# A change to a kernel

A Trainium2 kernel in raw Bass. Each change is traced through the code before it is run; then its result is given, and at the end why.

## The inputs

From the reference program:

~~~python
D_MODEL = 1024
BATCH = 1
SEQ = 256
DEPTH = 2
HEAD_DIM = 64
N_HEADS_A = 8
N_HEADS_B = 8
N_KV_B = 2
GQA_GROUP = N_HEADS_B // N_KV_B
DILATED_BRANCHES = ((128, 1), (512, 4), (2048, 16))
SWA_WINDOW = 128
BLK = 128
ROPE_THETA = 10000.0
D_FF = 3584
N_EXPERTS = 8
TOP_K = 2
RMS_EPS = 1e-5
WIDTH_A = N_HEADS_A * HEAD_DIM
WIDTH_B = N_HEADS_B * HEAD_DIM
KV_WIDTH_B = N_KV_B * HEAD_DIM
MIX_WIDTH = WIDTH_A + WIDTH_B
IN_SIZES = (WIDTH_A, WIDTH_A, WIDTH_A, WIDTH_B, KV_WIDTH_B, KV_WIDTH_B)
IN_WIDTH = sum(IN_SIZES)
IN_SPLITS = tuple(int(c) for c in np.cumsum(IN_SIZES)[:-1])
N_DENSE = (DEPTH + 1) // 2
N_MOE = DEPTH // 2
DEPTH_2 = 1
CTX_LEN = 256
GRID_W = 64
N_HEADS = 8
D_ATTN = N_HEADS * 2 * HEAD_DIM
D_HYENA = D_MODEL
SHORT_CONV = 3
FILTER_EMB = 33
FILTER_ORDER = 64
DECAY_TARGET = 1e-2
FAST_DECAY_PCT = 0.3
SLOW_DECAY_PCT = 1.5
D_FF_2 = 2816
Q_BLOCK = 128
N_MOD = 9
N_PROJ = 3 * D_HYENA + 3 * D_ATTN + 2 * D_MODEL
EPS = 1e-6
_drawn_inputs = setup_inputs
def setup_inputs(seed=0):
    out = dict(first_inputs(seed))
    for name, value in second_inputs(seed + 1).items():
        if name != "x":
            out[name + "_2"] = value
    return out
def setup_inputs(seed=0):
    import zlib
    import numpy as np
    out = dict(_drawn_inputs(seed))
    spreads = {}
    factors = {'mix_norm_a': 3.757,
     'mix_norm_b': 3.913,
     'sinks': 4.783,
     'ffn_norm': 3.191,
     'final_norm': 2.795,
     'b_ada_2': 3.733,
     'norm_g_2': 4.8,
     'hy_conv_b_2': 36.881,
     'filt_b1_2': 4.479,
     'filt_b2_2': 4.377,
     'filt_b3_2': 3.135,
     'filt_freq_2': 8.0,
     'lambda_k1_2': 24.632,
     'subln_g_2': 64.0,
     'lambda_q2_2': 3.835,
     'lambda_k2_2': 6.613}
    for name, (base, spread) in spreads.items():
        noise = np.random.default_rng([zlib.crc32(name.encode()), seed]).standard_normal(out[name].shape)
        drawn = base * np.exp(spread * noise) if base else spread * noise
        out[name] = jnp.asarray(drawn.astype(out[name].dtype))
    for name, factor in factors.items():
        out[name] = (out[name] * factor).astype(out[name].dtype)
    return out
~~~

## The kernel

This version passes the check below. Parts that the changes do not touch are left out, as marked.

~~~python
import math
from contextlib import ExitStack
import numpy as np
import concourse.bass as bass
from concourse import mybir
F32 = mybir.dt.float32
F32R = mybir.dt.float32r
I32 = mybir.dt.int32
U32 = mybir.dt.uint32
ALU = mybir.AluOpType
ACT = mybir.ActivationFunctionType
X = mybir.AxisListType.X
P = 128
# ... lines 14 to 38 left out
def shape_constants():
    L = SEQ
    parts = {}
    parts["ident"] = np.eye(P)
# ... lines 43 to 76 left out
    ph = freq * (t[:P, None] + 0.5)
# ... lines 78 to 103 left out
def build(nc, t, out, AT1, N1, AT2, N2):
    ctx = ExitStack()
    with ctx:
# ... lines 107 to 159 left out
        with nc.sbuf_tensor("arena", [P, AR_N], F32) as arena:
# ... lines 161 to 172 left out
        def ar(off, *shape):
            n = int(np.prod(shape))
            assert off + n <= AR_N, (off, n)
            v = arena[:, off:off + n]
            if len(shape) == 1:
                return v
            if len(shape) == 2:
                return v.rearrange("p (a b) -> p a b", a=shape[0])
            return v.rearrange("p (a b c) -> p a b c", a=shape[0], b=shape[1])
        vec_row = arow[:, :, :].rearrange("p w n -> p (w n)")
        qkT = ar(0, 14, SEQ)
        S = [ar(3584, 4, 384), ar(5120, 4, 384)]
        PT = ar(6656, 4, 384)
        qkv = ar(13072, TILES, QKV)
        kdup = ar(17680, TILES, 2 * P)
# ... lines 188 to 199 left out
        xgT = ar(0, KC, P)
        ye = ar(1024, D)
        sel = ar(2048, TILES, P)
        returned = hT[:, :, :].rearrange("p k n -> p (k n)"), ar(0, TILES * D)
        chosen = ar(2816, TILES, NE)
        xrow = xn[:, 0, :]
        blank = ar(18192, 256)
        sgW, hhW = (hT[:, k:k + 4, :].rearrange("p k n -> p (k n)").rearrange("p (t n) -> p t n", t=TILES) for k in (0, 4))
        KF = ar(0, 4, D)
        folds = [ar(4096, 4, SEQ), xn[:, 1, :].rearrange("p (c n) -> p c n", c=4)]
        c2 = ar(5120, N2)
        H0 = 5120 + N2
        hs, hd, ha = ar(H0, TILES, D), ar(H0 + 2048, TILES, D), ar(H0 + 4096, TILES, D)
        flt = ar(H0 + 6144, 1024)
        decay = ar(H0 + 6144 + 1024, D)
        H0 -= D
        x0T, uT = ar(H0, KC, SEQ), ar(H0 + 2048, KC, SEQ)
        utok = ar(H0 + 4096, TILES, D)
        Y = ar(H0 + 6144, 4, D)
        assert H0 + 6144 + 4096 <= AR_N
        YH = ar(0, TILES, D)
        V2 = ar(2048, 4, D)
        qT2 = ar(6144 + 256, KC, SEQ)
# ... lines 223 to 230 stand in the diff
        split_h = [hcTR, hTR]
        split_c = [xnR[:, :, :].rearrange("p t n -> p (t n)").rearrange("p (k n) -> p k n", k=KC), hcTR]
        split_x = [xs[:, 1, :, :], hTR]
        x_tok = ar(0, TILES, D)
        Kc, Vc = gateG[:, 0:2, :], cs
        YD = ar(2048, TILES, D)
        def late_dst(nm, tt, n):
            v, c = (YH, n) if nm == "hyo" else (qraw, n) if nm == "q2" else (kraw, n) if n < 2 else (V2, n - 2)
# ... lines 239 to 243 left out
        def qk_dst(i):
            c = 2 * (i % 4)
            return kT2[:, c:c + 2, SEQ:2 * SEQ] if i < 4 else qT2[:, c:c + 2, :] if i < 8 else kT2[:, c:c + 2, 0:SEQ]
        ps = ctx.enter_context(nc.psum_tensor("ps", [P, 8, 512], F32))
# ... lines 248 to 253 left out
        ident = k1("ident")
# ... lines 255 to 269 left out
        pj_act, pj_dve = sem("pj_act"), sem("pj_dve")
# ... lines 271 to 276 left out
        rope_ready, qt_tp, qt_act, qt_dve = (sem(n) for n in ("rope_ready", "qt_tp", "qt_act", "qt_dve"))
# ... lines 278 to 295 left out
        a, b, s, f, ja, jd, q, xc = 0, 0, 0, 0, 0, 0, 0, 0
        ph = {}
        A_LANDED, TILES_THROUGH, landed, through = [], [], [[0, 0], [0, 0]], 0
# ... lines 299 to 307 left out
        def proj(name, nb, tiles=2, by="both", split=False):
            nonlocal ja, jd, q
            ph[name] = dict(a=a, nb=nb, ja=ja, jd=jd, td=through, tiles=tiles, by=by, q=q, name=name)
            q += nb if split else 0
            take(nb, 1, tiles)
            ja += {"both": nb * tiles // 2, "act": nb * tiles}.get(by, 0)
            jd += {"both": nb * tiles // 2, "dve": nb * tiles}.get(by, 0)
# ... lines 315 to 347 left out
        proj("hyo", 2, split=True)
        proj("gt2", 4, by="act", split=True)
        proj("dao", 2, by="dve", split=True)
        proj("wo", 2, by="post", split=True)
        TILES_THROUGH[ph["wo"]["a"]] += 1
        ffn("ff1", NB2)
        NORMS = ["ff0c", "mixc", "mixx"]
        LATE = [(nm, n) for nm, nb in (("z", 6), ("q2", 2), ("kv2", 4), ("hyo", 2), ("gt2", 4), ("dao", 2), ("wo", 2)) for n in range(nb)]
# ... lines 356 to 361 stand in the diff
        call = {n: i for i, n in enumerate(NORMS)}
        XR = {n: i + 1 for i, n in enumerate(["out0", "dense", "out1", "moe", "final", "ff0c", "ff0x"])}
        SQ = {n: i + 1 for i, n in enumerate(["ff0c", "final", "ff0c_out", "mixc", "ff0x_out", "mixx"])}
        PN, at = {}, dict(std=0, xn=0, tp=0, hi=0, lo=0)
        for nm in ("attn0", "mix0", "ffn0", "attn1", "mix1", "ffn1", "ff0x", "ff1"):
# ... lines 367 to 421 left out
        def emptied(p, i, u, tt):
            T = p["tiles"]
            if p["by"] == "both":
                return (pj_act, i * T + (T // 2 * u + tt // 2 + 1 + p["ja"])) if tt % 2 == 0 else (pj_dve, i * T + (T // 2 * u + tt // 2 + 1 + p["jd"]))
            if p["by"] == "act":
                return pj_act, i * (2 * T) + (T * u + tt + 1 + p["ja"])
            return pj_dve, i * (2 * T) + (T * u + tt + 1 + p["jd"])
# ... lines 429 to 438 left out
        def _(sp):
# ... lines 440 to 463 left out
                def A(n, i, u):
                    a0 = p["a"] + u
                    for h in range(2):
                        if isinstance(i, int) and i == 0 and a0 - 2 not in SPLIT:
                            half_free(a0, h)
                        else:
                            sp.wait_ge(A_split, e * (2 * nb) + i * 4 + (2 * (p["q"] + u) - 3 + h))
                        sl = slice(4 * h, 4 * h + 4)
                        sp.dma_start(ringA[:, a0 % 2, sl, 0:FB], w2d(wg)[:, sl, bass.ds(n * FB, FB)]).then_inc(A_full[a0 % 2][h], 16)
                        sp.dma_start(ringA[:, a0 % 2, sl, FB:BW], w2d(wu)[:, sl, bass.ds(n * FB, FB)]).then_inc(A_full[a0 % 2][h], 16)
# ... lines 474 to 504 left out
                def A(e, i, u):
                    a0 = p["a"] + u
                    for h in range(2):
                        if isinstance(e, int) and e == 0 and isinstance(i, int) and i == 0:
                            half_free(a0, h)
                        else:
                            sp.wait_ge(A_split, e * (2 * nb) + i * 4 + (2 * (p["q"] + u) - 3 + h))
                        sl = slice(4 * h, 4 * h + 4)
                        sp.dma_start(ringA[:, a0 % 2, sl, :], w2d((wg, wu)[u](e))[:, sl, bass.ds(i * BW, BW)]).then_inc(A_full[a0 % 2][h], 16)
# ... lines 514 to 614 left out
            load_proj(ph["hyo"], t["w_hy_out_2"])
            load_proj(ph["gt2"], t["w_in_2"], 6 * D)
# ... lines 617 to 627 left out
        def _(pe):
            mm = nc.tensor.matmul
            tr = nc.tensor.transpose
            LOW_ROWS_LAST, LOW_WEIGHTS_LAST = ((0, 0), (0, 1), (1, 0)), ((0, 0), (1, 0), (0, 1))
            def idle_products(n):
                for _ in range(n):
                    mm(ps[:, 0, :], ident, c1[:, 0:BW], start=True, stop=True)
            def norm(c):
                for k in range(KC):
# ... lines 637 to 641 left out
                    if k == 2 and c == call["mixx"]:
                        pe.wait_ge(pj_act, ph["kvc"]["ja"] + 2)
                    for tt in range(TILES):
                        last = tr(ps[:, norm_bank(k), tt * P:(tt + 1) * P], xn[:, tt, k * P:(k + 1) * P], ident)
# ... lines 646 to 649 left out
            def turn_rows(nm, tt, hf):
                p = PN[nm]
                pe.wait_ge(pn_xn, p["xn"] + (2 * hf + tt if p["mixed"] else tt) + 1)
                for j in range(4):
                    last = tr(ps[:, rows_bank(nm, tt, hf), j * P:(j + 1) * P], tokens(nm)[:, tt, (4 * hf + j) * P:(4 * hf + j + 1) * P], ident)
# ... lines 655 to 659 left out
            def project_split(p, nm, after):
                nb, T = p["nb"], p["tiles"]
                if p["ja"]:
                    pe.wait_ge(pj_act, p["ja"])
                    pe.wait_ge(pj_dve, p["jd"])
# ... lines 665 to 688 left out
            def project(p, lhs, bank=lambda u, tt: 4 + 2 * u + tt, last_cols=BW, between=None):
                nb, T = p["nb"], p["tiles"]
                if p["ja"]:
                    pe.wait_ge(pj_act, p["ja"])
                    pe.wait_ge(pj_dve, p["jd"])
# ... lines 694 to 964 left out
            def heads(l):
# ... lines 966 to 970 left out
                def turn_heads(c):
                    pe.wait_ge(rope_ready, 3 * l + (1 if c < 8 else 2 if c < 12 else 3))
                    before = c // 2 - 1 if c < 8 else 3 if c < 10 else c // 2
                    if c >= 4:
                        pe.wait_ge(qt_act if c % 2 == 0 else qt_dve, 7 * l + before)
# ... lines 976 to 978 left out
                    last.then_inc(qt_tp, 1)
                def scores(g):
                    gi = 4 * l + g
                    if gi:
                        pe.wait_ge(nm_ready, gi)
                    for j in range(4):
                        cq, ck, o, _ = head(4 * g + j)
                        mm(ps[:, 4 + j, 0:P], qkT[o:o + HD, cq, 0:P], qkT[o:o + HD, ck, 0:P], start=True, stop=True)
                        last = mm(ps[:, 4 + j, P:384], qkT[o:o + HD, cq, P:SEQ], qkT[o:o + HD, ck, :], start=True, stop=True)
                    last.then_inc(sc_done, 1)
                def turn_weights(g, js):
                    gi = 4 * l + g
                    pe.wait_ge(e_ready, gi + 1)
                    for j in js:
                        if 4 * gi + j >= 2:
                            pe.wait_ge(pt_act if j % 2 == 0 else pt_dve, 2 * gi + j // 2)
                        for q in range(3):
                            last = tr(ps[:, 2 + j % 2, q * P:(q + 1) * P], S[g % 2][:, j, q * P:(q + 1) * P], ident)
# ... lines 997 to 1017 left out
                pe.wait_ge(qt_act, 7 * l + 4)
                pe.wait_ge(qt_dve, 7 * l + 4)
                scores(0)
# ... lines 1021 to 1025 left out
                scores(1)
                spreads(0)
                mods(1)
                pe.wait_ge(qt_act, 7 * (l + 1))
                pe.wait_ge(qt_dve, 7 * (l + 1))
                for g in range(4):
# ... lines 1032 to 1043 left out
                    if g < 2:
                        scores(g + 2)
# ... lines 1046 to 1056 left out
            for g in range(3):
                r = VROWS[g]
                last = tr(ps[:, 7, g * P:g * P + r], vst[0:r, g, :], ident[0:r, 0:r])
            last.then_inc(vt_done, 1)
            for l in range(2):
# ... lines 1062 to 1073 left out
                for _ in range(0 if l else 16):
                    tr(ps[:, 6, 0:P], ident, ident)
# ... lines 1076 to 1126 left out
            def context_tile(q):
                p, tt = ph["kvc"], q % 2
                a0 = p["a"] + q // 2
                if q >= 2:
                    pe.wait_ge(pj_act, p["ja"] + q - 1)
# ... lines 1132 to 1153 left out
            pe.wait_ge(pj_act, ph["kvc"]["ja"])
# ... lines 1155 to 1204 left out
            def turn_u(half):
                for tt in range(TILES):
                    for c in range(4):
                        last = tr(ps[:, 2 * (2 - half) + tt, c * P:(c + 1) * P], folds[half][:, c, tt * P:(tt + 1) * P], ident)
# ... lines 1209 to 1247 left out
            def late(nm, n, h, lhs, low=None):
                p, base = ph[nm], ph["q2"]
                weights_high(p, n, h)
                for tt in range(TILES):
                    before = {("q2", 1): (ut_copied, 4), ("kv2", 0): (pj_dve, base["jd"] + 2) if tt else (pj_act, base["ja"] + 2), ("kv2", 1): (y_ready, 2),
                              ("kv2", 2): (i_used, 4), ("kv2", 3): (pj_dve, base["jd"] + 3) if tt else (pj_act, base["ja"] + 3), ("hyo", 0): (i_used, KC),
                              ("hyo", 1): (pj_dve, base["jd"] + 4) if tt else (pj_act, base["ja"] + 4), ("q2", 0): (z_used, 22)}[nm, n]
# ... lines 1255 to 1269 left out
            pe.wait_ge(pj_act, ph["q2"]["ja"] + 1)
            pe.wait_ge(pj_dve, ph["q2"]["jd"] + 1)
# ... lines 1272 to 1280 left out
                    late("kv2", n, h, split_h)
            for n in range(2):
                for h in range(2):
                    if n == 0:
                        pe.wait_ge(u_high, 4 * (h + 1))
# ... lines 1286 to 1305 stand in the diff
                    pe.wait_ge(s2_exp, n - 1)
# ... lines 1307 to 1312 stand in the diff
                if half == 0 and tile >= 2:
                    pe.wait_ge(pj_act, p["ja"] + tile - 1)
                if tt == 0:
                    weights_high(p, tile // 2, half)
                m = products(p, tile // 2, half, ps[:, bank, :], tt, split_h)
                if half:
                    m.then_inc(tile_done, 1)
# ... lines 1320 to 1330 stand in the diff
                last.then_inc(s2_tp, 1)
                if n + 2 < NU:
                    scores(n + 2)
                pe.wait_ge(s2_pt, n + 1)
                if n:
                    pe.wait_ge(s2_o, n)
                for q in range(4):
                    last = mm(ps[:, 0, 0:P], PT2[:, n % 2, q * P:(q + 1) * P], (V2 if q < 2 else Vc)[:, q % 2, h * P:(h + 1) * P], start=q == 0, stop=q == 3)
                last.then_inc(s2_pv, 1)
            def turn_out(src, at, hf):
                for tt in range(TILES):
                    if at == 0:
                        pe.wait_ge(o_scaled, 2 * hf + tt + 1)
                    for j in range(4):
                        last = tr(ps[:, ot_bank(at, hf, tt), j * P:(j + 1) * P], src[:, tt, (4 * hf + j) * P:(4 * hf + j + 1) * P], ident)
# ... lines 1346 to 1348 left out
            for n in range(2):
                for h in range(2):
                    weights_high(p, n, h)
                    for tt in range(TILES):
                        if n == 0 and h == 0 and tt == 1:
                            pe.wait_ge(s2_o, NU)
                            pe.wait_ge(pj_act, ph["gt2"]["ja"] + 8)
# ... lines 1356 to 1366 left out
            free, p = p["jd"], ph["wo"]
            for n, h, tt in ((0, 0, 0), (0, 0, 1), (0, 1, 0), (1, 0, 0), (1, 1, 0), (0, 1, 1), (1, 0, 1), (1, 1, 1)):
# ... lines 1369 to 1372 left out
                if h == 0:
                    pe.wait_ge(pj_dve, free + 2 * n + tt + 1)
# ... lines 1375 to 1443 left out
        def _(act):
# ... lines 1445 to 1465 left out
            def chunks(c, scale, bias, dst, parts=False):
                for k in range(0, KC, 2):
                    act.wait_ge(nt_tp, 8 * c + k + 1)
                    kw = {} if bias is None else dict(bias=bias(k))
                    A(dst[:, k, :], ps[:, norm_bank(k), 0:SEQ], ACT.Copy if bias is None else ACT.Identity, scale=scale(k), **kw).then_inc(nt_act, 1)
                    if parts and k % 4 == 2:
# ... lines 1472 to 1474 left out
                        A(xs[:, 0, 4 * h:4 * h + 4, :], dst[:, 4 * h:4 * h + 4, :], ACT.Copy).then_inc(xs_high, 1)
# ... lines 1476 to 1483 left out
            def rows_high(nm, tt, hf, scale):
                p = PN[nm]
                act.wait_ge(pn_tp, p["tp"] + rows_at(nm, tt, hf) + 1)
                for j in range(4):
                    k = 4 * hf + j
                    dst = hT[:, k, tt * P:(tt + 1) * P] if p["plain"] else xs[:, 0, k, tt * P:(tt + 1) * P]
                    last = A(dst, ps[:, rows_bank(nm, tt, hf), j * P:(j + 1) * P], ACT.Copy, scale=scale(k))
                last.then_inc(pn_hi, 1)
            def late_high(p, n, h):
                a0 = p["a"] + n
                if not (p["name"] == "wo" and n == 1):
                    act.wait_ge(*((tile_done, TILES_THROUGH[a0 - 1]) if h else (A_lo_free, a0)))
                weight_high(p, n, h)
            def weight_high(p, n, h):
# ... lines 1498 to 1500 left out
                A(high(p["name"], n, h)[:, :, 0:cols], ringA[:, a0 % 2, 4 * h:4 * h + 4, 0:cols], ACT.Copy).then_inc(A_high, 1)
            def copy_out(p, dst, func=ACT.Copy, last_cols=BW, bank=lambda u, tt: 4 + 2 * u + tt, straight=True):
                nb, T = p["nb"], p["tiles"]
                for n, i, u in pairs(act, nb, straight=straight):
                    cols = last_cols if nb % 2 and isinstance(n, int) and n == nb - 1 else BW
                    for tt in range(0, T, 2 if p["by"] == "both" else 1):
                        act.wait_ge(tile_done, i * (2 * T) + (u * T + tt + 1 + p["td"]))
                        A(dst(tt, n, cols), ps[:, bank(u, tt), 0:cols], func).then_inc(pj_act, 1)
            def A_parts(p, e, i, u, h, fresh=False):
# ... lines 1510 to 1516 left out
                A(As[:, h, 0, :, :], ringA[:, (p["a"] + u) % 2, 4 * h:4 * h + 4, :], ACT.Copy).then_inc(A_high, 1)
            def x_parts(src, c, high=xs_high):
# ... lines 1519 to 1523 left out
                for h in range(2):
                    A(xs[:, 0, 4 * h:4 * h + 4, :], src[:, 4 * h:4 * h + 4, :], ACT.Copy).then_inc(high, 1)
            def feed(p, T, e=0, ahead=False, head=1, leads=True, drains=True, before=None, within=None, split_rows=None, early=False):
                nb = p["nb"]
                def hidden(i, u):
                    for tt in range(T):
# ... lines 1530 to 1533 left out
                        A(hds[:, tt if T == 2 else u, 0, :, :].rearrange("p a b -> p (a b)"), ps[:, 2 + tt, 0:FB], ACT.Copy).then_inc(hd_high, 2 // T)
                def body(i, u, last):
# ... lines 1536 to 1541 left out
                    nxt = (i + 1, 0) if u else (i, 1)
                    lead = early and isinstance(i, int) and i == 0 and u == 0
                    if lead:
                        act.wait_ge(A_full[(p["a"] + 1) % 2][0], A_LANDED[p["a"] + 1])
                        A(Bs[:, :, 0, :], by_rows(ringA[:, (p["a"] + 1) % 2, 0:4, :]), ACT.Copy).then_inc(A_high, 1)
                    elif not last or ahead:
                        A_parts(p, e, *nxt, 0)
# ... lines 1549 to 1551 left out
                    if last and drains:
                        act.wait_ge(B_full[b0 % 2], e * (8 * nb) + i * 16 + 16 * (b0 // 2 + 1))
                        A(down_home(p, b0)[0], ringB[:, b0 % 2, :, :], ACT.Copy).then_inc(B_high, 1)
# ... lines 1555 to 1560 left out
                    if not last or ahead:
                        A_parts(p, e, *nxt, 1)
# ... lines 1563 to 1573 left out
                    A(Bs[:, :, 0, :], ringB[:, b0 % 2, :, :], ACT.Copy).then_inc(B_high, 1)
                blocks(act, nb, body, head)
            def spread_row(n, bank=1):
                m, half = n // 2, n % 2
                for q in range(UNITS[n]):
                    act.wait_ge(spread, units_before(n) + q + 1)
                    if m in COL_OF:
                        A(modT[:, COL_OF[m], 4 * half:4 * half + 4, :], ps[:, bank, 0:8].rearrange("p (k w) -> p k w", w=2), ACT.Copy).then_inc(spread_copied, 1)
                    else:
                        A(gateG[:, GATE_OF[m][q][0], half * BW:(half + 1) * BW], ps[:, bank if bank == 1 else bank + q, :], ACT.Copy).then_inc(spread_copied, 1)
            def modulation(n, bank=1):
# ... lines 1585 to 1587 left out
                A(arow[:, n % 2, :], ps[:, bank, :], ACT.Copy).then_inc(row_copied, 1)
            def unit_high(e, i, u, h):
# ... lines 1590 to 1595 left out
                A(As[:, h, 0, :, :], ringA[:, (p["a"] + u) % 2, 4 * h:4 * h + 4, :], ACT.Copy).then_inc(A_high, 1)
            def part_high(e, i, u, T, bank=2):
                p = ph["moe"]
                for tt in range(T):
# ... lines 1600 to 1603 left out
                    A(hds[:, u if T == 1 else tt, 0, :, :].rearrange("p a b -> p (a b)"), ps[:, bank if T == 1 else tt, 0:FB], ACT.Copy).then_inc(hd_high, 2 // T)
            def pair_high(e, i):
# ... lines 1606 to 1610 left out
                A(hds[:, :, 0, :, :], ps[:, 2, :].rearrange("p (u q c) -> p u q c", u=2, q=2), ACT.Copy).then_inc(hd_high, 4)
# ... lines 1612 to 1619 left out
            def down_high(e, i, u, dst=None, back=1):
# ... lines 1621 to 1626 left out
                A(Bs[:, :, 0, :] if dst is None else dst, ringB[:, b0 % 2, :, :], ACT.Copy).then_inc(B_high, 1)
            def all_tokens(e):
                def body(i, u, last):
                    nxt = (i + 1, 0) if u else (i, 1)
# ... lines 1631 to 1640 left out
            def context_high(h):
                act.wait_ge(nt_act, 4 * (call["ff0c"] + 1))
                act.wait_ge(nt_dve, 4 * (call["ff0c"] + 1))
                A(split_c[0][:, 4 * h:4 * h + 4, :], hcT[:, 4 * h:4 * h + 4, :], ACT.Copy).then_inc(xs_high, 1)
            def rows_part(e, h):
                act.wait_ge(xg_ready, 2 * e + (h + 1))
                A(xgs[:, 0, 4 * h:4 * h + 4, :], xgT[:, 4 * h:4 * h + 4, :], ACT.Copy).then_inc(xg_high, 1)
            def keep_y(e):
                act.wait_ge(scattered, 16 * e + 16)
                A(small[:, 354:355], slot_of[:, bass.ds(e, 1), 1].bitcast(F32), ACT.Copy).then_inc(gcol_kept, 1)
                act.wait_ge(gcol_kept, e + 1)
                act.wait_ge(down_done, e * (2 * NB1) + (ph["moe"]["s"] + 2 * NB1))
                A(ye, ps[:, 4:6, :].rearrange("p a b -> p (a b)"), ACT.Copy, scale=small[:, 354:355]).then_inc(acc_free, 1)
            def expert(e):
# ... lines 1655 to 1662 left out
                def body(i, u, last):
# ... lines 1664 to 1666 left out
                    nxt = (i + 1, 0) if u else (i, 1)
                    if not u and not lead:
                        pair_high(e, i - 1)
                    if last and final:
# ... lines 1671 to 1673 left out
                        act.wait_ge(tile_done, e * (2 * NB1) + nxt[0] * 4 + TILES_THROUGH[ph["moe"]["a"] - 1])
# ... lines 1675 to 1708 left out
            for l in range(2):
# ... lines 1710 to 1734 left out
                for n in range(5):
                    cols = FB if n == 4 else BW
                    act.wait_ge(tile_done, p["td"] + 2 * n + 1)
                    A(qkv[:, 0, n * BW:n * BW + cols], ps[:, 4 + 2 * (n % 2), 0:cols], ACT.Copy).then_inc(pj_act, 1)
# ... lines 1739 to 1741 left out
                def heads_out(c):
                    act.wait_ge(qt_tp, 14 * l + c + 1)
                    A(qkT[:, c, :], ps[:, qk_bank(c), 0:SEQ], ACT.Copy).then_inc(qt_act, 1)
# ... lines 1745 to 1772 left out
                for g in range(4):
                    for j in (0, 2):
                        act.wait_ge(pt_done, 4 * (4 * l + g) + j + 1)
                        A(PT[:, j, :], ps[:, 2, 0:384], ACT.Copy).then_inc(pt_act, 1)
# ... lines 1777 to 1810 left out
                nxt = ph["dense"] if l == 0 else ph["moe"]
                if l == 0:
                    A_parts(nxt, 0, 0, 0, 0, fresh=True)
                tile_stats(ffn, 0, x, [(pj_dve, p["jd"] + 3)])
                tile_root(0, 1, D)
                if l == 0:
                    A_parts(nxt, 0, 0, 0, 1, fresh=True)
                for hf in range(1 if l else 2):
                    rows_high(ffn, 0, hf, col(16 + 8 * l))
                tile_stats(ffn, 1, x, [(pj_dve, p["jd"] + 4)])
# ... lines 1821 to 1857 left out
            def x_rows(n):
# ... lines 1859 to 1868 left out
                if n == 4:
                    act.wait_ge(pn_hi, PN["ff0x"]["hi"] + 2)
                    act.wait_ge(pn_lo, PN["ff0x"]["lo"] + 2)
                    for h in range(2):
                        A(split_x[0][:, 4 * h:4 * h + 4, :], hT[:, 4 * h:4 * h + 4, :], ACT.Copy).then_inc(xs_high, 1)
# ... lines 1874 to 1889 left out
            def context_out(q):
                n, tt = q // 2, q % 2
                act.wait_ge(tile_done, ph["kvc"]["td"] + q + 1)
                A((Vc if n < 2 else Kc)[:, tt, (n % 2) * BW:(n % 2 + 1) * BW], ps[:, tt, :], ACT.Copy).then_inc(pj_act, 1)
# ... lines 1894 to 1915 left out
            for h in range(2):
                A(hcTR[:, 4 * h:4 * h + 4, :], hT[:, 4 * h:4 * h + 4, :], ACT.Copy).then_inc(xh_high, 1)
            act.wait_ge(B_low, ph["ff0x"]["b"] + NB2)
            for q in range(0, 8, 2):
# ... lines 1920 to 1922 left out
                A(KF[:, q // 2, 0:512], ps[:, 4 + q % 4, :], ACT.Copy).then_inc(k_copied, 1)
                if q < 4:
                    late_high(ph["z"], 0, q // 2)
            taps = lambda j, c: vcol[:, 1, 24 * j + c:24 * j + c + 1]
            def u_rows(half):
                for tt in range(TILES):
                    act.wait_ge(ut_tp, 2 * half + tt + 1)
                    A(utok[:, tt, half * 512:(half + 1) * 512], ps[:, 2 * (2 - half) + tt, :], ACT.Copy).then_inc(ut_copied, 1)
            for n in range(6):
                nxt = after_block["z", n]
                late_high(*nxt, 0)
# ... lines 1934 to 1940 left out
                late_high(*nxt, 1)
            def linear_part(c):
                if c >= 4:
                    act.wait_ge(i_used, c - 3)
                A(i_tmp(c), uT[:, c, :], ACT.Copy, scale=vcol[:, 0, 112 + c:113 + c]).then_inc(i_lin, 1)
            def filtered_high(c):
                act.wait_ge(i_used, c + 1)
                A(split_u[0][:, c, :], uT[:, c, :], ACT.Copy).then_inc(u_high, 1)
                if c < 4:
                    linear_part(c + 4)
            def late_out(nm, n):
                act.wait_ge(tile_done, ph[nm]["td"] + 2 * n + 1)
                A(late_dst(nm, 0, n), ps[:, LATE_BANK[nm, n], :], ACT.Copy).then_inc(pj_act, 1)
            late_high(ph["q2"], 1, 0)
# ... lines 1955 to 1958 left out
            late_high(ph["q2"], 1, 1)
            late_high(ph["kv2"], 0, 0)
            late_out("q2", 1)
            late_high(ph["kv2"], 0, 1)
            for c in range(2):
                filtered_high(c)
            late_high(ph["kv2"], 1, 0)
# ... lines 1966 to 1968 left out
            late_high(ph["kv2"], 1, 1)
            for c in range(4, 6):
                filtered_high(c)
            late_high(ph["kv2"], 2, 0)
            for c in range(6, KC):
                filtered_high(c)
            late_out("kv2", 1)
            late_high(ph["kv2"], 2, 1)
            for nm, n in LATE[10:14]:
# ... lines 1978 to 1989 stand in the diff
                    act.wait_ge(s2_tp, n - 1)
                for m in range(2):
                    last = A(E2[:, n % 2, m, :], ps[:, 4 + 2 * (n % 2) + m, :], ACT.Exp, bias=small[:, 400 + 2 * (n % 2) + m:401 + 2 * (n % 2) + m],
                             scale=SCALE, accum_out=small[:, 404 + 2 * (n % 2) + m:405 + 2 * (n % 2) + m])
                last.then_inc(s2_exp, 1)
            def head_square(n):
                act.wait_ge(s2_o, n + 1)
                h, tt = n // 2, n % 2
                return A(fnrow[:, n % 8 * P:(n % 8 + 1) * P], O2[:, tt, h * P:(h + 1) * P], ACT.Square, accum_out=small[:, 416 + 8 * tt + h:417 + 8 * tt + h])
            def head_roots(q, heads):
# ... lines 2000 to 2006 stand in the diff
                    act.wait_ge(s2_pv, n - 1)
                A(PT2[:, n % 2, :], ps[:, 2, :], ACT.Copy).then_inc(s2_pt, 1)
                if n % 4 == 2 or n % 4 == 3 and n < 15:
                    late_high(*after_block["gt2", n // 4], n % 2)
                if n < 14:
# ... lines 2012 to 2018 left out
                if n % 2:
                    tile, p = n // 2, ph["gt2"]
                    act.wait_ge(tile_done, p["td"] + tile + 1)
                    b, tt = tile // 2, tile % 2
                    A((SGh if b < 2 else SGd)[:, tt, (b % 2) * BW:(b % 2 + 1) * BW], ps[:, 1 + 2 * tt, :], ACT.Copy).then_inc(pj_act, 1)
            ch.done(head_square(15))
            head_roots(1, slice(7, 8))
            def out_high(at, hf, **kw):
                for tt in range(TILES):
                    act.wait_ge(ot_tp, at + 2 * hf + tt + 1)
                    A(hcTR[:, 4 * hf:4 * hf + 4, tt * P:(tt + 1) * P], ps[:, ot_bank(at, hf, tt), :].rearrange("p (k n) -> p k n", k=4), ACT.Copy, **kw).then_inc(ot_hi, 1)
            out_high(0, 0, scale=small[:, 257:258])
            late_high(ph["dao"], 0, 1)
            out_high(0, 1, scale=small[:, 257:258])
            act.wait_ge(pj_act, ph["gt2"]["ja"] + 8)
# ... lines 2034 to 2037 left out
            late_high(ph["dao"], 1, 0)
            late_high(ph["dao"], 1, 1)
            late_high(p, 0, 0)
            out_high(4, 0)
            late_high(p, 0, 1)
            out_high(4, 1)
            late_high(p, 1, 0)
            late_high(p, 1, 1)
# ... lines 2046 to 2057 left out
            def split_rows(tt):
# ... lines 2059 to 2064 left out
                for hf in range(2):
                    A(xs[:, 0, 4 * hf:4 * hf + 4, sl], hT[:, 4 * hf:4 * hf + 4, sl], ACT.Copy).then_inc(pn_hi, 1)
# ... lines 2067 to 2091 left out
        def _(dve):
# ... lines 2093 to 2142 left out
            def weight_low(p, n, h):
                a0 = p["a"] + n
                cols = FB if p["nb"] % 2 and n == p["nb"] - 1 else BW
                dve.wait_ge(A_high, 2 * (p["q"] + n) + h + 1)
                V.tensor_tensor(ringL[:, a0 % 2, 4 * h:4 * h + 4, 0:cols], ringA[:, a0 % 2, 4 * h:4 * h + 4, 0:cols],
                                f32(high(p["name"], n, h)[:, :, 0:cols]), ALU.subtract).then_inc(A_split, 1)
            def copy_out(p, dst, last_cols=BW, bank=lambda u, tt: 4 + 2 * u + tt):
                nb, T = p["nb"], p["tiles"]
                for n, i, u in pairs(dve, nb, straight=True):
                    cols = last_cols if nb % 2 and n == nb - 1 else BW
                    for tt in range(1, T, 2):
                        dve.wait_ge(tile_done, n * T + tt + 1 + p["td"])
                        V.tensor_copy(dst(tt, n, cols), ps[:, bank(u, tt), 0:cols]).then_inc(pj_dve, 1)
            def add_out(p, n, tt):
                dve.wait_ge(tile_done, 2 * n + tt + 1 + p["td"])
                x_ = x[:, tt, n * BW:(n + 1) * BW]
                V.tensor_tensor(x_, x_, ps[:, 4 + 2 * n + tt, :], ALU.add).then_inc(pj_dve, 1)
# ... lines 2160 to 2172 left out
            def feed(p, T, e=0, ahead=False, head=1, leads=True, drains=True, after=None, within=None, split_rows=None, settles=True, early=False):
# ... lines 2174 to 2180 left out
                def body(i, u, last):
# ... lines 2182 to 2185 left out
                    nxt = (i + 1, 0) if u else (i, 1)
# ... lines 2187 to 2189 left out
                    elif not last or ahead:
                        A_parts(p, e, *nxt, 0)
# ... lines 2192 to 2204 left out
                    if not last or ahead:
                        A_parts(p, e, *nxt, 1)
# ... lines 2207 to 2278 left out
            def expert(e):
# ... lines 2280 to 2288 left out
                def body(i, u, last):
                    lead = first and isinstance(i, int) and i == 0
                    nxt = (i + 1, 0) if u else (i, 1)
# ... lines 2292 to 2373 left out
            for l in range(2):
# ... lines 2375 to 2401 left out
                for n in range(5):
                    cols = FB if n == 4 else BW
                    dve.wait_ge(tile_done, p["td"] + 2 * n + 2)
                    V.tensor_copy(qkv[:, 1, n * BW:n * BW + cols], ps[:, 5 + 2 * (n % 2), 0:cols]).then_inc(pj_dve, 1)
                    if l == 0 and n == 1:
                        wait((table_ready, 2))
                    if n in (1, 2):
                        wait((pj_act, p["ja"] + 2), (pj_dve, p["jd"] + 2))
                        rope_heads(n - 1, 0, 8)
                        if n == 2:
                            dve.sem_inc(rope_ready, 1)
                    if n == 3:
                        wait((pj_act, p["ja"] + 4), (pj_dve, p["jd"] + 4))
                        for tt in range(TILES):
                            rope_heads(tt, 1536, 4)
                        dve.sem_inc(rope_ready, 1)
# ... lines 2418 to 2420 left out
                def heads_out(c):
                    dve.wait_ge(qt_tp, 14 * l + c + 1)
                    V.tensor_copy(qkT[:, c, :], ps[:, qk_bank(c), 0:SEQ]).then_inc(qt_dve, 1)
# ... lines 2424 to 2457 left out
                wait((pj_act, p["ja"] + 5), (pj_dve, p["jd"] + 5))
                for tt in range(TILES):
                    rope_heads(tt, 2048, 1, dup=True)
                dve.sem_inc(rope_ready, 1)
# ... lines 2462 to 2487 left out
                nxt = ph["dense"] if l == 0 else ph["moe"]
# ... lines 2489 to 2498 left out
                if l == 0:
                    for h in range(2):
                        A_parts(nxt, 0, 0, 0, h)
# ... lines 2502 to 2511 left out
                dve.wait_ge(pj_dve, p["jd"] + 4)
# ... lines 2513 to 2567 left out
            with dve.Else():
# ... lines 2569 to 2572 left out
                def all_tokens(e):
                    def body(i, u, last):
                        nxt = (i + 1, 0) if u else (i, 1)
                        if u:
                            gate_times_up(e, i, 2)
                        for h in range(2):
                            unit_low(e, *nxt, h)
# ... lines 2580 to 2673 left out
            for q in range(1, 8, 2):
                wait((k_mm, q + 1), (k_copied, q))
                V.tensor_copy(KF[:, q // 2, 512:D], ps[:, 4 + q % 4, :]).then_inc(k_copied, 1)
                if q < 4:
                    weight_low(ph["z"], 0, q // 2)
# ... lines 2679 to 2690 left out
            for n in range(6):
                nxt = after_block["z", n]
                weight_low(*nxt, 0)
                for c in range(4 * n, 4 * n + 4):
                    if c % 4 == 2 and n < 5:
                        weight_low(*nxt, 1)
# ... lines 2697 to 2710 left out
            weight_low(ph["q2"], 0, 1)
            def late_out(nm, n):
                dve.wait_ge(tile_done, ph[nm]["td"] + 2 * n + 2)
                V.tensor_copy(late_dst(nm, 1, n), ps[:, LATE_BANK[nm, n] + 1, :]).then_inc(pj_dve, 1)
            for half in range(2):
# ... lines 2716 to 2718 left out
                for par in range(2):
# ... lines 2720 to 2727 left out
                    if par == 0:
                        ch.done(last)
                        weight_low(ph[("q2", "kv2")[half]], 1 - half, 0)
# ... lines 2731 to 2736 left out
                weight_low(ph[("q2", "kv2")[half]], 1 - half, 1)
# ... lines 2738 to 2740 left out
            for c in range(KC):
# ... lines 2742 to 2747 left out
                if c == 4:
                    weight_low(ph["kv2"], 1, 0)
                if c:
                    filtered_low(c - 1)
                if c == 6:
                    weight_low(ph["kv2"], 1, 1)
# ... lines 2754 to 2757 left out
            def rotate_late(v, tt):
                ch.done(rotate(v[:, tt, :], v[:, tt, :], 16, 2, cos2[:, tt, :], sin2[:, tt, :]))
                if tt:
                    dve.sem_inc(rope_ready, 1)
# ... lines 2762 to 2769 left out
            kv, hy, base = ph["kv2"], ph["hyo"], ph["q2"]
            weight_low(kv, 2, 0)
            late_out("kv2", 0)
            weight_low(kv, 2, 1)
            late_out("kv2", 1)
            weight_low(kv, 3, 0)
            wait((pj_act, base["ja"] + 2), (pj_dve, base["jd"] + 2), (rope2_in, 16 * 6))
            rotate_late(qraw, 0)
            weight_low(kv, 3, 1)
            late_out("kv2", 2)
            rotate_late(qraw, 1)
            weight_low(hy, 0, 0)
            wait((pj_act, base["ja"] + 4), (pj_dve, base["jd"] + 4))
            rotate_late(kraw, 0)
            weight_low(hy, 0, 1)
            late_out("kv2", 3)
            rotate_late(kraw, 1)
            weight_low(hy, 1, 0)
            late_out("hyo", 0)
            weight_low(hy, 1, 1)
# ... lines 2790 to 2799 stand in the diff
            ch.done(V.tensor_scalar(lam, lam, LAM_INIT, None, ALU.add))
            def rowmax(n):
                m = 2 * (n % 2)
                dve.wait_ge(s2_mm, n + 1)
                ch.done(V.tensor_reduce(small[:, 396 + m:398 + m], ps[:, 4 + m:6 + m, :], X, ALU.max))
# ... lines 2805 to 2809 left out
            def heads_scaled(q, heads):
                dve.wait_ge(s2_o, 14 + 2 * q)
                dve.wait_ge(sl_std, q + 1)
                to, of = (small[:, o:o + 16].rearrange("p (t h) -> p t h", t=TILES)[:, :, heads] for o in (416, 432))
                ch.done(V.reciprocal(to, of))
                for tt in range(TILES):
# ... lines 2816 to 2822 stand in the diff
                ri = small[:, 408 + m:410 + m]
                ch.done(V.reciprocal(ri, small[:, 404 + m:406 + m]))
                ch.done(V.tensor_tensor(ri[:, 1:2], ri[:, 1:2], lam, ALU.mult))
                e0, e1 = E2[:, n % 2, 0, :], E2[:, n % 2, 1, :]
                ch.done(V.tensor_scalar(e1, e1, ri[:, 1:2], None, ALU.mult))
# ... lines 2828 to 2832 left out
                if n % 4 == 3 and n < 15:
                    weight_low(ph["gt2"], n // 4 + 1, 0)
                if n % 4 == 0 and n:
                    weight_low(ph["gt2"], n // 4, 1)
                if n < 14:
                    rowmax(n + 2)
                if n == 14:
                    weight_low(ph["dao"], 0, 0)
# ... lines 2841 to 2851 left out
            def mix(n, tt):
                p, c = ph["dao"], slice(n * BW, (n + 1) * BW)
                dve.wait_ge(tile_done, p["td"] + 2 * n + tt + 1)
                V.tensor_tensor(YD[:, tt, c], ps[:, 4 + 2 * n + tt, :], SGd[:, tt, c], ALU.mult).then_inc(pj_dve, 1)
                dve.wait_ge(pj_dve, p["jd"] + 2 * n + tt + 1)
                V.tensor_tensor(YH[:, tt, c], YH[:, tt, c], YD[:, tt, c], ALU.add).then_inc(y_mixed, 1)
            out_low(0, 0, small[:, 257:258])
            weight_low(ph["dao"], 0, 1)
# ... lines 2860 to 2862 left out
            weight_low(ph["dao"], 1, 0)
# ... lines 2864 to 2866 left out
            weight_low(ph["dao"], 1, 1)
            p = ph["wo"]
            weight_low(p, 0, 0)
# ... lines 2870 to 2872 left out
            weight_low(p, 0, 1)
            out_low(4, 1)
            for h in range(2):
                weight_low(p, 1, h)
# ... lines 2877 to 2946 left out
~~~

## The check

Each version is built for the chip and then run in the instruction-level simulator with its race detector on. The run must end, and the outputs must be finite and agree with the reference within bounds. A version can fail by a data race, a semaphore race, a deadlock, NaN or inf, wrong values, a read of memory that it has not written, or a refusal by the build. The simulator fills memory that was never written with NaN and refuses most reads of bytes that still belong to an earlier tile.

## Change 1, to the kernel above

~~~diff
--- before.py
+++ after.py
@@ -223,8 +223,8 @@
         kT2 = ar(8192 + 256, KC, 2 * SEQ)
         kraw = ar(12288 + 256, 4, D)
         qraw = ar(4096, TILES, D)
-        E2 = ar(12288 + 256, 2, 2, 512)
-        PT2 = ar(12288 + 256 + 2048, 2, 512)
+        E2 = ar(12288 + 256 + 2048, 2, 2, 512)
+        PT2 = ar(12288 + 256, 2, 512)
         O2 = ar(16384 + 256, TILES, D)
         SGh, SGd = xn[:, :, :], ar(4096, TILES, D)
         split_u = [arenaR[:, o:o + 2048].rearrange("p (k n) -> p k n", k=KC) for o in (H0, H0 + 2048)]
@@ -356,6 +356,7 @@
         LATE_BANK = {("q2", 0): 0, ("q2", 1): 2, ("kv2", 0): 2, ("kv2", 1): 4, ("kv2", 2): 0, ("kv2", 3): 2, ("hyo", 0): 6, ("hyo", 1): 4}
         def ot_bank(at, hf, tt):
             return 6 + tt if at == 0 and hf == 0 else 2 * hf + tt
+        TURNS = (0, 4, 8, 1, 5, 9, 2, 6, 10, 3, 7, 11)
         def back(c):
             return ps[:, c // 2 if c < 4 else 6 + (c - 4) // 2, c % 2 * SEQ:(c % 2 + 1) * SEQ]
         after_block = {u: (ph[v[0]], v[1]) for u, v in zip(LATE, LATE[1:])}
@@ -1286,20 +1287,6 @@
                     late("hyo", n, h, split_u, (u_split, 4 * (h + 1)) if n == 0 else None)
             pe.wait_ge(pj_act, ph["q2"]["ja"] + 6)
             pe.wait_ge(pj_dve, ph["q2"]["jd"] + 6)
-            for i in range(12):
-                c = 2 * (i % 4)
-                if i == 4 or i == 8:
-                    pe.wait_ge(rope_ready, 6 + i // 4)
-                if i >= 4:
-                    pe.wait_ge(qt_act if i % 2 == 0 else qt_dve, 14 + i // 2 - 1)
-                for q in range(4):
-                    src = (Kc, qraw, kraw)[i // 4][:, q % 2, (c + q // 2) * P:(c + q // 2 + 1) * P]
-                    last = tr(ps[:, i % 4, q * P:(q + 1) * P], src, ident)
-                last.then_inc(qt_tp, 1)
-            pe.wait_ge(qt_act, 14 + 6)
-            pe.wait_ge(qt_dve, 14 + 6)
-            pe.wait_ge(pj_act, ph["gt2"]["ja"])
-            pe.wait_ge(pj_dve, ph["gt2"]["jd"])
             def scores(n):
                 h, tt = n // 2, n % 2
                 if n >= 2:
@@ -1307,6 +1294,24 @@
                 for m in range(2):
                     last = mm(ps[:, 4 + 2 * (n % 2) + m, :], qT2[HD * m:HD * m + HD, h, tt * P:(tt + 1) * P], kT2[HD * m:HD * m + HD, h, :], start=True, stop=True)
                 last.then_inc(s2_mm, 1)
+            for j in range(12):
+                i = TURNS[j]
+                c = 2 * (i % 4)
+                if j == 1:
+                    pe.wait_ge(rope_ready, 8)
+                if j >= 4:
+                    pe.wait_ge(qt_act if j % 2 == 0 else qt_dve, 14 + j // 2 - 1)
+                if j == 4:
+                    pe.wait_ge(qt_act, 14 + 2)
+                    pe.wait_ge(qt_dve, 14 + 1)
+                    pe.wait_ge(pj_act, ph["gt2"]["ja"])
+                    pe.wait_ge(pj_dve, ph["gt2"]["jd"])
+                    scores(0)
+                    scores(1)
+                for q in range(4):
+                    src = (Kc, qraw, kraw)[i // 4][:, q % 2, (c + q // 2) * P:(c + q // 2 + 1) * P]
+                    last = tr(ps[:, j % 4, q * P:(q + 1) * P], src, ident)
+                last.then_inc(qt_tp, 1)
             def gates_part(n):
                 p, tile, half = ph["gt2"], n // 2, n % 2
                 tt, bank = tile % 2, 1 + 2 * (tile % 2)
@@ -1320,11 +1325,13 @@
                 elif tt == TILES - 1:
                     m.then_inc(A_lo_free, 1)
             NU = 16
-            scores(0)
-            scores(1)
+            pe.wait_ge(qt_dve, 14 + 5)
             for n in range(NU):
                 h = n // 2
                 gates_part(n)
+                if n == 0:
+                    pe.wait_ge(qt_act, 14 + 6)
+                    pe.wait_ge(qt_dve, 14 + 6)
                 pe.wait_ge(s2_p, n + 1)
                 for q in range(4):
                     last = tr(ps[:, 2, q * P:(q + 1) * P], E2[:, n % 2, 0, q * P:(q + 1) * P], ident)
@@ -1978,12 +1985,16 @@
                 nxt = after_block[nm, n]
                 late_high(*nxt, 0)
                 late_out(nm, n)
-                late_high(*nxt, 1)
-            for i in range(0, 12, 2):
-                act.wait_ge(qt_tp, 28 + i + 1)
-                A(qk_dst(i), ps[:, i % 4, :].rearrange("p (c n) -> p c n", c=2), ACT.Copy).then_inc(qt_act, 1)
+                if (nm, n) != ("hyo", 1):
+                    late_high(*nxt, 1)
+            def turned_out(j):
+                act.wait_ge(qt_tp, 28 + j + 1)
+                A(qk_dst(TURNS[j]), ps[:, j % 4, :].rearrange("p (c n) -> p c n", c=2), ACT.Copy).then_inc(qt_act, 1)
             act.wait_ge(lam_ready, 1)
             A(small[:, 388:390], small[:, 384:386], ACT.Exp).then_inc(lam_ready, 1)
+            turned_out(0)
+            turned_out(2)
+            turned_out(4)
             def weigh(n):
                 act.wait_ge(s2_max, n + 1)
                 if n >= 2:
@@ -2000,7 +2011,11 @@
                 at, to = (small[:, o:o + 16].rearrange("p (t h) -> p t h", t=TILES)[:, :, heads] for o in (416, 432))
                 A(to, at, ACT.Sqrt, scale=1.0 / P, bias=epsc[1e-6]).then_inc(sl_std, 1)
             weigh(0)
+            turned_out(6)
             weigh(1)
+            late_high(ph["gt2"], 0, 1)
+            turned_out(8)
+            turned_out(10)
             for n in range(16):
                 act.wait_ge(s2_tp, n + 1)
                 if n >= 2:
@@ -2790,10 +2805,11 @@
             lambda_sums()
             weight_low(ph["gt2"], 0, 0)
             late_out("hyo", 1)
-            for i in range(1, 12, 2):
-                dve.wait_ge(qt_tp, 28 + i + 1)
-                V.tensor_copy(qk_dst(i), ps[:, i % 4, :].rearrange("p (c n) -> p c n", c=2)).then_inc(qt_dve, 1)
-            weight_low(ph["gt2"], 0, 1)
+            def turned_out(j):
+                dve.wait_ge(qt_tp, 28 + j + 1)
+                V.tensor_copy(qk_dst(TURNS[j]), ps[:, j % 4, :].rearrange("p (c n) -> p c n", c=2)).then_inc(qt_dve, 1)
+            turned_out(1)
+            turned_out(3)
             wait((lam_ready, 2))
             lam = small[:, 390:391]
             ch.done(V.tensor_tensor(lam, small[:, 388:389], small[:, 389:390], ALU.subtract))
@@ -2816,7 +2832,11 @@
                     o_ = O2[:, tt, :].rearrange("p (h d) -> p h d", d=P)[:, heads, :]
                     V.tensor_tensor(o_, o_, to[:, tt, :].unsqueeze(2).broadcast_to([P, heads.stop - heads.start, P]), ALU.mult).then_inc(o_scaled, 1)
             rowmax(0)
+            turned_out(5)
             rowmax(1)
+            for j in (7, 9, 11):
+                turned_out(j)
+            weight_low(ph["gt2"], 0, 1)
             for n in range(16):
                 m = 2 * (n % 2)
                 dve.wait_ge(s2_exp, n + 1)
~~~

### Trace

1. The hunks in order.
 - Views: E2 moves from arena 12544 to 14592, PT2 from 14592 to 12544.
 - TURNS is added, a permutation of the 12 key and query turns.
 - PE: the old turn loop goes; after `scores` comes a permuted loop with `scores(0)`, `scores(1)` inside it at j=4 (banks 0-3 and 4-7; qt_tp, qt_act, qt_dve, rope_ready, pj_act, pj_dve).
 - PE unit loop: wait on qt_dve 19, gates, then at n=0 qt_act 20 and qt_dve 20.
 - ACT: `late_high(gt2,0,1)` moves past `weigh(1)`; even turns are copied around the lambda Exp and `weigh`.
 - DVE: odd turns are copied around lambda, `rowmax(0)` and `rowmax(1)`; `weight_low(gt2,0,1)` moves later.

2. Arena extents, in floats. kraw is 12544 to 16640, four rows of 1024. The turns read `[:, q % 2, ...]`, so only rows 0 and 1, 12544 to 14592; `rotate_late(kraw, 0/1)` names the same rows. E2 has 2*2*512 = 2048 floats: 14592 to 16640, ending where O2 begins. PT2 has 1024 floats: 12544 to 13568. kT2 ends at 12544. The move takes E2 off the live kraw rows, which is needed since `weigh(0)` now runs while kraw is still being turned. It puts PT2 on kraw row 0.

3. Can PT2 be written while a turn still reads kraw? ACT's first PT2 write follows `act.wait_ge(s2_tp, n + 1)` with n=0. The s2_tp increment rides on the transposes of unit 0, after all twelve turns on PE. The Trainium skill says matmuls start and complete in program order, so turn 11 has read kraw by then. This closes. The floats 15616 to 16640 were outside the old E2 and PT2 but belonged to the kraw view; no printed line puts other live data there. The definitions of `rotate` and `high` are left out.

4. Other old data under E2 and the turn destinations: split_u, Y and the Hyena buffers may overlap them. PE issues the last hyo product before turn 0, and each copy waits `qt_tp, 28 + j + 1`. E2's first write comes later still, through s2_mm and s2_max. DVE's own filtered parts fed those hyo products. Ordered.

5. The permutation. j to i is 0:0, 1:4, 2:8, 3:1, 4:5, 5:9, 6:2, 7:6, 8:10, 9:3, 10:7, 11:11; each i appears once. Source `(Kc, qraw, kraw)[i // 4]` and destination `qk_dst(i)` both use i, and bank and owner use j on both sides. qk_dst(0) is kT2 columns 256:512, qk_dst(8) is kT2 0:256, qk_dst(4) is qT2. The mapping is unchanged.

6. Rope. Turn 0 reads Kc, which the old loop also read before a rope wait. Turn 1 reads qraw and turn 2 kraw; `pe.wait_ge(rope_ready, 8)` at j=1 covers both. The late increments come after `rotate_late(qraw, 1)` and `rotate_late(kraw, 1)`, giving 7 and 8. DVE does both before the hyo copies, so nothing later is needed for 8.

7. Bank reuse in the loop. j=4 (bank 0) wants turn 0 copied: `14 + 4//2 - 1` = qt_act 15, ACT's first copy. j=5 (bank 1): qt_dve 15, turn 1. j=8 (bank 0): qt_act 17, the third ACT copy, turn 4. j=11 (bank 3): qt_dve 18, the fourth DVE copy, turn 7. All match. The first use of banks 0 to 3 is guarded by pj at `ph["q2"]["ja"] + 6` and its DVE twin, which cover q2 and kv2 (2+4).

8. Are scores(0) and scores(1) too early? Both have h=0 and read qT2 chunk 0 and kT2 chunk 0, all 512 columns. The writers are turn 0 (ACT first), turn 1 (DVE first) and turn 2 (ACT second). The waits are qt_act 16 and qt_dve 15, exactly these. Banks 4 to 7 last held hyo; LATE_BANK gives 6 and 4, with tile 1 one bank up. `pj_act, ph["gt2"]["ja"]` and its DVE twin equal base+8, meaning both hyo blocks are copied out. Turn 3's copy may run at the same time, but it goes to kT2 chunks 2:4.

9. Scores of later heads. scores(2) and scores(3) use h=1, which is chunk 1 of the same first turns. scores(4) needs turns 3, 4 and 5. All are issued after n=0's waits on 20 and 20, which count all six copies of each engine.

10. PSUM in the unit loop. gates_part(0) writes bank 1, last used by turn 9, which is DVE's fifth copy: `pe.wait_ge(qt_dve, 14 + 5)` fits. Transposes of E2 write bank 2, last used by turn 10, ACT's sixth: qt_act 20. Bank 0 for the output products was turn 8, and bank 3 for tile 1 was turn 11, DVE's sixth. Both come after the 20s. No two engines meet in a bank.

11. Deadlock, followed by queue. ACT: hyo copies, lam wait 1, Exp, turns 0, 2, 4, weigh(0), turn 6, weigh(1), late_high, turns 8, 10. DVE: lambda_sums, weight_low(gt2,0,0), late_out, turns 1, 3, lam wait 2, lam arithmetic, rowmax(0), turn 5, rowmax(1), turns 7, 9, 11, weight_low(gt2,0,1).
 - Exp precedes ACT's first turn, so DVE's lam wait is met.
 - PE turns 0 to 3 need only rope and bank releases; scores(0) and scores(1) then need ACT turn 2 and DVE turn 1, both free to go.
 - Turn 4 needs no weigh. ACT turn 4 completes, rowmax(0) has s2_mm 1, and weigh(0) has s2_max 1.
 - PE turns 5 to 7 need ACT 16 and DVE 16, already present. Turn 8 needs ACT turn 4; turn 9 needs DVE turn 5, after rowmax(0); turn 10 needs ACT turn 6, after weigh(0); turn 11 needs DVE turn 7, after rowmax(1). rowmax(1) needs only scores(1), already issued. No cycle appears.

12. Gate weights. `gates_part(0)` takes half 0 only: `late_high(gt2,0,0)` remains in the hyo loop (LATE[10:14] ends with hyo 1) and `weight_low(gt2,0,0)` precedes the DVE turns. `gates_part(1)` takes half 1, whose parts now finish after weigh(1) and DVE turn 11. Does any of them wait on n=1? `late_high` with h=1 waits `tile_done, TILES_THROUGH[a0 - 1]`, the end of hyo 1, already finished. The n=0 wait for qt_act 20 sits behind this late_high, which needs nothing from PE's n=0. A_high stays ordered: (0,0), (0,1), then (1,0) at ACT's n=2. A_split likewise: the next low part comes at DVE's n=3. Counts still mean the same pieces.

13. E2 against its readers. weigh(0) and weigh(1) fill separate halves, each for the first time; weigh(n>=2) waits s2_tp n-1. The copies inserted between rowmax calls touch neither `small` nor the score banks. Operands keep their shapes; ACT and DVE write the turns to SBUF as fp32, and TURNS is defined in the scope enclosing all engines.

14. Weighing. Every moved read has a counted wait that names its writer, the queues admit an order, and bank handoffs are exact. The riskiest new access is scores(0) reading kT2 and qT2 in the middle of the turns; `pe.wait_ge(qt_act, 14 + 2)` and `pe.wait_ge(qt_dve, 14 + 1)` close it. Next is PT2 over kraw row 0, closed by the s2_tp wait. The remainder is unseen use of arena 15616 to 16640. The forecast is a pass.

Verdict before the run: it passes the check (chance of passing: 88 in 100).

### Result

The version passed the check. It also gave the right result on a Trainium2 chip.

## Why change 1 passed

A near version failed with a data race:

~~~text
RaceCondition: Single-core race (core 0)
READ(arena) without proper synchronization with prior op WRITE(arena) which is DVE instruction #1395, but this READ is only synchronized with DVE instructions through #1394.
Prior Instruction I-16076 : DVE TensorCopy wait:S[qt_tp]>=30 out=[dt.float32@arena_set+6400:[[18688, 128], [1, 512]]] in=[dt.float32@ps_set+512:[[4096, 128], [1, 512]]]  update:S[qt_dve]++1
[cut]
~~~

From that version to this one:

~~~diff
--- before.py
+++ after.py
@@ -224,6 +224,6 @@
         kraw = ar(12288 + 256, 4, D)
         qraw = ar(4096, TILES, D)
-        E2 = ar(12288 + 256, 2, 2, 512)
-        PT2 = ar(12288 + 256 + 2048, 2, 512)
+        E2 = ar(12288 + 256 + 2048, 2, 2, 512)
+        PT2 = ar(12288 + 256, 2, 512)
         O2 = ar(16384 + 256, TILES, D)
         SGh, SGd = xn[:, :, :], ar(4096, TILES, D)
@@ -1304,4 +1304,5 @@
                 if j == 4:
                     pe.wait_ge(qt_act, 14 + 2)
+                    pe.wait_ge(qt_dve, 14 + 1)
                     pe.wait_ge(pj_act, ph["gt2"]["ja"])
                     pe.wait_ge(pj_dve, ph["gt2"]["jd"])
~~~

The place most easily broken is `scores(0)`, now issued at j=4 among the turns. It reads chunk 0 of qT2 and kT2, which turns 0, 1 and 2 fill: ACT copies 0 and 2, DVE copies 1. The removed block had drained both counts at `14 + 6`. Now `pe.wait_ge(qt_act, 14 + 2)` and `pe.wait_ge(qt_dve, 14 + 1)` cover the three writers.

The near version lacked the qt_dve line. At j=4 the loop's own wait is on qt_act, because j is even, so PE had not waited for DVE turn 1. The message's writer waits qt_tp 30, which is 28 + 1 + 1. It reads ps_set+512, bank 1, and writes arena_set+6400, where qT2 starts. The printed part does not name the reader; it is likely a `scores(0)` matmul. The rule is from the message: a read must be synchronised with the earlier write.

The E2 and PT2 swap guards a second place. With E2 at 12544, `weigh(0)` on ACT would write kraw row 0 with nothing ordering it after PE turns 5, 8 and 11, which read that row, and `weigh(1)` would write row 1 with nothing ordering it after turns 8 and 11. That race is likely, but no run shows it alone. PT2 may sit there, since its first write waits on s2_tp, behind turn 11 on PE.

The trace in hindsight. Step 8 decided it: it names turns 0, 1 and 2 and the two waits, and the near run fails without the second. Steps 2 and 3 rightly explain the swap. Step 11 has one false phrase, "need ACT 16 and DVE 16, already present": PE has by then waited for qt_act 16 but only qt_dve 15. j=5 needs qt_dve 15, and qt_dve 16, turn 3's copy, is first waited for at j=7. DVE makes that copy before the lambda wait, so no cycle follows. Steps 2 to 4 rest partly on left-out definitions (`rotate`, `high`, other arena users). The passing run settles the doubt about 15616 to 16640 for the simulator, and the chip run gave the right result.

To carry over. When a consumer is moved up among producers shared by two engines, list which engine writes each piece it reads and check for a counted wait on each; also check that buffers overlaid on the producers' source are not written before the last read.
